# A change to a kernel

A Trainium2 kernel in Tile. Each change is traced through the code before it is run; then its result is given, and at the end why.

## The inputs

From the reference program:

~~~python
D_MODEL = 1024
BATCH = 1
SEQ = 512
DEPTH = 2
N_MIXERS = 2
N_POOL_LAYERS = (DEPTH + 1) // 2
N_ATTN_LAYERS = DEPTH // 2
ALPHA = (2.0 * DEPTH) ** 0.25
BETA = (8.0 * DEPTH) ** -0.25
LN_EPS = 1e-5
POOL_WINDOWS = (2, 4, 8, 16)
N_GROUPS = len(POOL_WINDOWS)
GROUP_W = D_MODEL // N_GROUPS
HEAD_DIM = 64
N_HEADS = D_MODEL // (2 * HEAD_DIM)
V_DIM = 2 * HEAD_DIM
D_ATTN = N_HEADS * V_DIM
Q_BLOCK = 128
NUM_BUCKETS = 32
MAX_EXACT = NUM_BUCKETS // 2
MAX_DISTANCE = 128
D_FF = ((int(math.ceil(8 * D_MODEL / 3)) + 255) // 256) * 256
kernel_name = "hybrid_pool_diffattn_deepnorm"
_drawn_inputs = setup_inputs
def setup_inputs(seed: int = 0) -> dict:
    key = jax.random.key(seed)
    ks = jax.random.split(key, 20)
    f32 = jnp.float32
    nrm = lambda k, s: jax.random.normal(k, s, f32)
    x = nrm(ks[0], (BATCH, SEQ, D_MODEL))
    pool_w = nrm(ks[1], (N_POOL_LAYERS, N_GROUPS, GROUP_W, GROUP_W)) * (GROUP_W ** -0.5) * BETA
    pool_scale = 1.0 + 0.02 * nrm(ks[2], (N_POOL_LAYERS, D_MODEL))
    w_qk = nrm(ks[3], (N_ATTN_LAYERS, D_MODEL, 2 * D_ATTN)) * (D_MODEL ** -0.5)
    w_v = nrm(ks[4], (N_ATTN_LAYERS, D_MODEL, D_ATTN)) * (D_MODEL ** -0.5) * BETA
    w_qkv = jnp.concatenate([w_qk, w_v], axis=-1)
    w_o = nrm(ks[5], (N_ATTN_LAYERS, D_ATTN, D_MODEL)) * (D_ATTN ** -0.5) * BETA
    lam_p = 0.1 * nrm(ks[6], (N_ATTN_LAYERS, 4, HEAD_DIM))
    subln_g = 1.0 + 0.02 * nrm(ks[7], (N_ATTN_LAYERS, V_DIM))
    rel_table = 0.5 * nrm(ks[8], (NUM_BUCKETS, N_HEADS))
    w_gate = nrm(ks[9], (DEPTH, D_MODEL, D_FF)) * (D_MODEL ** -0.5) * BETA
    w_up = nrm(ks[10], (DEPTH, D_MODEL, D_FF)) * (D_MODEL ** -0.5) * BETA
    w_down = nrm(ks[11], (DEPTH, D_FF, D_MODEL)) * (D_FF ** -0.5) * BETA
    ln_mix_g = 1.0 + 0.02 * nrm(ks[12], (DEPTH, D_MODEL))
    ln_mix_b = 0.02 * nrm(ks[13], (DEPTH, D_MODEL))
    ln_ffn_g = 1.0 + 0.02 * nrm(ks[14], (DEPTH, D_MODEL))
    ln_ffn_b = 0.02 * nrm(ks[15], (DEPTH, D_MODEL))
    return {"x": x, "pool_w": pool_w, "pool_scale": pool_scale, "w_qkv": w_qkv, "w_o": w_o,
            "lam_p": lam_p, "subln_g": subln_g, "rel_table": rel_table, "w_gate": w_gate,
            "w_up": w_up, "w_down": w_down, "ln_mix_g": ln_mix_g, "ln_mix_b": ln_mix_b,
            "ln_ffn_g": ln_ffn_g, "ln_ffn_b": ln_ffn_b}
def setup_inputs(seed=0):
    import zlib
    import numpy as np
    out = dict(_drawn_inputs(seed))
    spreads = {}
    factors = {'pool_scale': 8.0, 'subln_g': 8.0}
    for name, (base, spread) in spreads.items():
        noise = np.random.default_rng([zlib.crc32(name.encode()), seed]).standard_normal(out[name].shape)
        drawn = base * np.exp(spread * noise) if base else spread * noise
        out[name] = __import__('jax').numpy.asarray(drawn.astype(out[name].dtype))
    for name, factor in factors.items():
        out[name] = (out[name] * factor).astype(out[name].dtype)
    return out
~~~

## The kernel

This version passes the check below. Parts that the changes do not touch are left out, as marked.

~~~python
import math
from contextlib import ExitStack
import numpy as np
import concourse.bass as bass
import concourse.tile as tile
from concourse import mybir
from concourse._compat import with_exitstack
from concourse.masks import make_identity
F32 = mybir.dt.float32
F32R = mybir.dt.float32r
BF16 = mybir.dt.bfloat16
AF = mybir.ActivationFunctionType
ALU = mybir.AluOpType
P = 128
S = 512
D = 1024
# ... lines 17 to 19 left out
SB = S // P
FB = FF // P
# ... lines 22 to 24 left out
GW = D // 4
# ... lines 26 to 32 left out
LINE = 640
OFF = [0, 128, 384, 768]
AOFF = [896, 256, 640, 0]
AW = 1408
NSC = 1280
WARM = 6
WBUFS = 6
RAWS = 5
HALF = FB // 2
# ... lines 42 to 52 stand in the diff
    nc = tc.nc
    keep = ctx.enter_context(tc.tile_pool(name="keep", bufs=1))
    ps = ctx.enter_context(tc.tile_pool(name="ps", bufs=8, space=bass.MemoryType.PSUM))
    dram = ctx.enter_context(tc.tile_pool(name="dram", bufs=1, space=bass.MemoryType.DRAM))
    def bank(name):
        return ps.tile([P, 512], F32, tag="bank", name=name)
    xt = keep.tile([P, 2, 2, KB, 256], F32R, name="xt")
    def region(name):
        return keep.tile([P, 8192], F32R, tag="region", name=name)
    pooled = region("pooled").rearrange("p (i k t) -> p i k t", i=2, k=KB)
    ph, pl = pooled[:, 0], pooled[:, 1]
    def weight_pair(name):
        return tuple(
            keep.tile([P, 1024], F32R, tag=f"w{q}", name=f"{name}{q}", bufs=WBUFS) for q in "hl"
        )
    first_pair = weight_pair("pw0")
    res = keep.tile([P, SB, D], F32, name="res")
# ... lines 70 to 75 left out
    total = wall.shape[0] + EXTRA + SPARE
    shift = []
    sources = {}
    def fetch(upto):
        while fetched[0] < min(upto, total):
            c = fetched[0]
            raw = keep.tile([P, 1024], F32, tag="raw", name=f"raw{c}", bufs=RAWS)
            if c in sources and len(sources[c].shape) == 2:
                raws[c] = raw
                nc.sync.dma_start(out=raw, in_=sources[c])
            elif c in sources:
                src = sources[c]
                raws[c] = raw[:, : 512 * src.shape[1]]
                nc.sync.dma_start(out=raws[c].rearrange("p (j t) -> p j t", t=512), in_=src)
            else:
                raws[c] = raw
                nc.sync.dma_start(out=raw, in_=wall[c - sum(n for a, n in shift if c >= a)])
            fetched[0] += 1
    def split(dst_h, dst_l, src, scale=1.0, low=None):
        if scale != 1.0:
            nc.scalar.mul(dst_h, src, scale)
            nc.vector.scalar_tensor_tensor(
                dst_l, src, scale, dst_h.bitcast(F32), op0=ALU.mult, op1=ALU.subtract
# ... lines 99 to 102 left out
    def cast(upto):
# ... lines 104 to 109 left out
    def ready(upto, low=None):
# ... lines 111 to 121 left out
        nc.tensor.matmul(acc, ah, bh, start=start, stop=False)
        nc.tensor.matmul(acc, ah, bl, start=False, stop=False)
        nc.tensor.matmul(acc, al, bh, start=False, stop=stop)
# ... lines 125 to 142 left out
    def residual(s, d, acc, scale=ALPHA):
        z = res[:, s, d * 512 : (d + 1) * 512]
        nc.vector.scalar_tensor_tensor(z, z, scale, acc, op0=ALU.mult, op1=ALU.add)
# ... lines 146 to 162 left out
    def norm(n, s, done=None):
# ... lines 164 to 173 left out
        halves = [slice(d * 512, (d + 1) * 512) for d in range(2)]
# ... lines 175 to 183 left out
    def affine(n, s):
        z = res[:, s, :]
        gb = gbs[n]
        nc.vector.tensor_tensor(z, z, gb[:, 0, :], op=ALU.mult)
        nc.vector.tensor_tensor(z, z, gb[:, 1, :], op=ALU.add)
    turns = {}
    def turns_of(n, s):
        turns[n, s] = [bank(f"pt{n}_{s}_{i}") for i in range(2)]
        for kk in range(KB):
            nc.tensor.transpose(
                turns[n, s][kk // 4][:, kk % 4 * P : (kk % 4 + 1) * P],
                res[:, s, kk * P : (kk + 1) * P],
# ... lines 196 to 198 left out
    def save_quarters():
        t = keep.tile([P, 2, 4, 256], F32, tag="gb", name=f"saved{len(gbs)}")
        for i in range(2):
            saved[0, i] = t[:, i]
    def turned_half(n, s, i, pt, y=None):
        own = y is not None
        if (s // 2, i) in saved:
            y = saved[s // 2, i][:, :, s % 2 * P : s % 2 * P + P]
        elif not own:
            y = keep.tile([P, 4, P], F32, tag="y", name=f"y{n}_{s}_{i}", bufs=2)
        for k in range(4):
            kk = 4 * i + k
            src = pt[:, k * P : (k + 1) * P]
            g, b = (t[:, n, kk : kk + 1] for t in (gT, bT))
            if own:
                nc.vector.tensor_scalar(
                    y[:, k, :], src, scalar1=g, scalar2=b, op0=ALU.mult, op1=ALU.add
# ... lines 216 to 218 left out
        return y
    def split_turned(s, i, y):
        o = (s % 2) * P
        split(*(xt[:, s // 2, j, 4 * i : 4 * i + 4, o : o + P] for j in range(2)), y)
    def turned(n, s):
        for i, pt in enumerate(turns.pop((n, s))):
            split_turned(s, i, turned_half(n, s, i, pt))
    def turn(n, s):
        turns_of(n, s)
# ... lines 228 to 242 stand in the diff
            nc.gpsimd.dma_start(out=dst[:, c], in_=src[:, c], accum_op=ALU.add)
    def copy_in_dram(dst, src):
        nc.gpsimd.dma_start(out=dst, in_=src)
    def sums_of(b11, b12, b21, b22, t1, t3, t4, t2):
        for step in (
            ((copy_in_dram, t1, b11), (copy_in_dram, t3, b12)),
            ((add_in_dram, t1, b12), (add_in_dram, t3, b22)),
            ((copy_in_dram, t2, t1),),
            ((add_in_dram, t2, b22),),
            ((copy_in_dram, t4, t2),),
            ((add_in_dram, t4, b21),),
        ):
            for f, dst, src in step:
# ... lines 256 to 263 stand in the diff
        for i in range(0, len(chains), 2):
            for _ in zip(*chains[i : i + 2]):
                yield
    ctx.enter_context(tc.manual_schedule())
    with tc.tile_pool(name="pool", bufs=1) as pp:
        nc.scalar.preload_act_table_set("silu_and_others")
        scrow = pp.tile([1, D], F32, name="scrow")
        nc.scalar.dma_start(out=scrow, in_=pscale)
        d0 = pp.tile([16, 4, 16], F32, name="d0")
        nc.scalar.dma_start(out=d0, in_=first)
        for c in (slice(0, 512), slice(512, D)):
# ... lines 275 to 286 left out
        after = pp.tile([P, 144], F32, name="after")
# ... lines 288 to 306 left out
        for i, t in enumerate((lng, lnb)):
# ... lines 308 to 331 left out
        made = {(i, g): bank(f"pool{i}_{g}") for i in range(2) for g in range(4)}
# ... lines 333 to 362 left out
        def shares(half, s, source, a, b, o, first=False):
            for k in range(KB):
                g = k // 2
                c = (k % 2) * 256 + o
                mm(
# ... lines 368 to 372 left out
                    skip_group_check=True,
# ... lines 374 to 383 left out
        def mixed(s, *ds):
# ... lines 385 to 387 left out
            for g in [2 * d + i for d in ds for i in range(2)]:
                h, l = pw[g // 2]
                o = acc[g // 2][:, (g % 2) * GW : (g % 2 + 1) * GW]
                for k in range(2):
                    kk = 2 * g + k
                    c0 = (g % 2) * 512 + k * GW
# ... lines 394 to 459 left out
        second = pp.tile([P, 4, P], F32, name="second")
# ... lines 461 to 480 left out
        line = pp.tile([HEADS, LINE], F32, name="line")
# ... lines 482 to 489 left out
    ROWS = [slice(k, k + n) for k, n in PAIRS]
    def ffn(layer, late):
        n = 2 * layer + 1
        final = n == 2 * DEPTH - 1
        c0 = base[0]
        split_pairs = SPLIT[layer]
        early_sums = layer > 0
        c1 = c0 + 2 * FB + SPARE * layer
        w1 = c1 - (EXTRA + SPARE) * layer
        tt = nc.vector.tensor_tensor
        with tc.tile_pool(name=f"ffn{layer}", bufs=1) as fp:
            hid = fp.tile([P, FB, S], F32, name=f"hid{layer}")
            xs = region(f"xs{layer}").rearrange("p (m i k t) -> p m i k t", m=4, i=2, k=4)
            order = [k + j * HALF for k in range(HALF) for j in range(2)]
            tsum = tsums[layer]
            ssum = dram.tile([P, 2, 2, HALF, 256], F32, name=f"ssum{layer}")
            def block(i, b):
                if PAIRS[i][1] == 2:
                    return wall[w1 + 4 * i + b]
                return wall[w1 + 20 + b // 2][:, (b % 2) * 512 : (b % 2 + 1) * 512]
            items = [(p, i) for p in DOWN for i in range(len(PAIRS))]
            made, drops, prepared = {}, {}, [0, 0]
            fetched_items = [0]
            held = [fetched[0] - divided[0]]
            def fetch_item(j):
                p, i = items[j]
                w = 512 * PAIRS[i][1]
                t = keep.tile([P, 1024], F32, tag="raw", name=f"r{layer}_{j}", bufs=RAWS)[:, :w]
                src = {"P1": 0, "P2": 2, "Q3": 3}
                if p in src:
                    nc.sync.dma_start(out=t, in_=block(i, src[p]))
                else:
                    m = {"Q5": 0, "P6": 3, "P7": 1, "Q4": 2}[p]
                    nc.sync.dma_start(out=t, in_=tsum[m, i, :, :w])
                drops[j] = t
            def refill():
                while held[0] < RAWS:
                    if fetched[0] < c1:
                        fetch(fetched[0] + 1)
                    elif fetched_items[0] < len(items):
                        fetch_item(fetched_items[0])
                        fetched_items[0] += 1
# ... lines 532 to 547 stand in the diff
                    for w in (
                        "low 0, sum 1, cast 1, sum 4, cast 3, cast 4, low 1, sum 2, cast 2, low 3, "
                        "low 2, sum 6, cast 5, cast 6, low 4, low 5, low 6"
# ... lines 551 to 560 stand in the diff
                for d in pair if kind == "sum" else (c,):
                    uses[d] = (kind, j)
            halves = {j: parts[c0 + j] for j in range(divided[0] - c0)}
            finished = set(halves)
            while steps and steps[0][1] in finished:
                steps.pop(0)
            steps = [w for w in steps if w[1] not in finished]
            def advance(upto, strict=False):
                upto = min(upto, len(chunks))
                while not all(j in finished for j in range(upto)):
                    kind, j = steps.pop(1 if strict and steps[0][1] >= upto else 0)
                    c, pair = chunks[j]
                    refill()
                    t = raws[c]
                    if kind == "sum":
                        tt(t, raws[pair[0]], raws[pair[1]], op=ALU.add)
                    elif kind == "cast":
                        halves[j] = weight_pair(f"g{layer}_{j}")
                        nc.scalar.copy(halves[j][0], t)
                    else:
                        h, l = halves[j]
                        tt(l, t, h.bitcast(F32), op=ALU.subtract)
                        finished.add(j)
                    for d in set((c,) + pair):
                        if uses[d] == (kind, j):
                            raws.pop(d)
                            held[0] -= 1
            def ahead(upto):
                advance(upto)
                if upto > len(chunks):
                    prepare(upto - len(chunks), upto - len(chunks))
            def product(acc, j, lo, hi):
                h, l = halves[j]
                for k in range(KB):
                    mm3(
                        wide(acc, lo, hi),
                        (h[:, k * P : (k + 1) * P], l[:, k * P : (k + 1) * P]),
                        x_at(k, lo, hi),
                        k == 0,
                        k == KB - 1,
                    )
            def gated(f, pg, pu):
                sg = keep.tile([P, S], F32, tag="y", name=f"sg{layer}_{f}", bufs=2)
                nc.scalar.activation(sg, pg, AF.Silu)
                tt(hid[:, f, :], sg, pu, op=ALU.mult)
            def quarter(a, i, b):
                return xt[:, a, i, 4 * b : 4 * b + 4, :]
            def spare(row):
                return hid[:, row : row + 2, :].rearrange("p r (a t) -> p (r a) t", a=2)
            def sums_of_x():
                def high(m, t):
                    nc.scalar.copy(xs[:, m, 0], t)
                def low(m, t):
                    tt(xs[:, m, 1], t, xs[:, m, 0].bitcast(F32), op=ALU.subtract)
                if early_sums:
                    r0, r1, r2, r3 = (saved[a, i] for a in (1, 0) for i in range(2))
                    saved.clear()
                else:
                    r0, r1, r2, r3 = spare(4), spare(15), spare(6), spare(17)
                    for a, b, t in ((0, 0, r2), (0, 1, r3), (1, 0, r0), (1, 1, r1)):
                        tt(t, quarter(a, 0, b).bitcast(F32), quarter(a, 1, b).bitcast(F32), op=ALU.add)
                        if b:
# ... lines 623 to 641 stand in the diff
            rows_of = hid.rearrange("p (j k) t -> p j k t", j=2)
            def term_slice(k):
                return slice(k % 2 * 512, (k % 2 + 1) * 512)
            def load_terms(k):
                if k < HALF - 1:
                    c = w1 + 4 * (k // 2)
                    src = wall[c : c + 4][:, :, term_slice(k)].rearrange("(j r) p t -> p j r t", j=2)
                else:
                    src = wall[w1 + 20 : w1 + 22].rearrange("j p (r t) -> p j r t", r=2)
                if k % 2 == 0 and k < HALF - 1:
                    t = rows_of[:, :, 9:11, :]
                else:
                    t = keep.tile([P, 2, 2, 512], F32, tag="gb", name=f"b{layer}_{k}")
                for j in range(2):
                    nc.gpsimd.dma_start(out=t[:, j], in_=src[:, j])
                nc.gpsimd.dma_start(out=t[:, 0], in_=src[:, :, 1], accum_op=ALU.add)
                terms[k] = t
            def add_terms(k):
                if k < HALF - 1:
                    c = w1 + 4 * (k // 2)
                    src = wall[c : c + 4][:, :, term_slice(k)].rearrange("(j r) p t -> p j r t", j=2)
                else:
                    src = wall[w1 + 20 : w1 + 22].rearrange("j p (r t) -> p j r t", r=2)
                if k % 2 == 0 and k < HALF - 1:
                    t = rows_of[:, :, 9:11, :]
                else:
                    t = keep.tile([P, 2, 2, 512], F32, tag="gb", name=f"b{layer}_{k}")
# ... lines 669 to 671 left out
                yield
                q(out=t[:, 0], in_=src[:, :, 1], accum_op=ALU.add)
                q(out=t[:, 1, 0], in_=src[:, 0, 1], accum_op=ALU.add)
                yield
                q(out=t[:, 1, 0], in_=src[:, 1, 1], accum_op=ALU.add)
                yield
# ... lines 678 to 681 left out
                owed.append((dst[2], src[:, 1, 0]))
                yield
            owed = []
            def settle():
                for dst, src in owed:
                    nc.gpsimd.dma_start(out=dst, in_=src, accum_op=ALU.add)
# ... lines 688 to 708 left out
            behind = []
            def weight_sums():
                g = sum_terms(summed_rows[0])
                summed_rows[0] += 1
                next(g)
                behind.append(g)
            def sum_hidden(k):
                first, second = hid[:, k, :256], hid[:, k, 256:]
                a12, a22 = hid[:, k + HALF, :256], hid[:, k + HALF, 256:]
                u = fp.tile([P, 2, 256], F32, tag="u", name=f"u{layer}_{k}", bufs=1)
                v = fp.tile([P, 2, 2, 256], F32R, tag="v", name=f"v{layer}_{k}", bufs=2)
                tt(u[:, 0, :], first, second, op=ALU.subtract)
                tt(second, second, a22, op=ALU.subtract)
                tt(u[:, 1, :], a12, first, op=ALU.subtract)
                tt(u[:, 1, :], u[:, 1, :], second, op=ALU.add)
                yield
                nc.scalar.copy(v[:, :, 0, :], u)
                yield
                tt(v[:, :, 1, :], u, v[:, :, 0, :].bitcast(F32), op=ALU.subtract)
                yield
                nc.scalar.dma_start(out=ssum[:, :, :, k, :], in_=v.bitcast(F32))
            def catch_up():
                for g in list(behind):
                    if next(g, g) is g:
                        behind.remove(g)
            def split_item(j):
# ... lines 735 to 738 left out
                else:
                    h, l = (t[:, :w] for t in weight_pair(f"d{layer}_{j}"))
                split(h, l, drops.pop(j))
                made[j] = (h, l)
            def left(j):
# ... lines 744 to 746 left out
                t = xs[:, j // 2 % 4, :, o : o + m, :]
                if p in ("P7", "Q3"):
                    nc.gpsimd.dma_start(out=t.bitcast(F32), in_=ssum[:, 0 if p == "P7" else 1, :, r, :])
                else:
                    q = slice(r.start + HALF, r.stop + HALF)
                    src = {
                        "P1": hid[:, r, :256], "Q5": hid[:, r, 256:], "P6": hid[:, r, :256],
                        "P2": hid[:, q, :256], "Q4": hid[:, q, 256:],
                    }[p]
                    if p == "P6":
                        tt(src, hid[:, r, 256:], src, op=ALU.subtract)
                    split(t[:, 0], t[:, 1], src)
                made[j] += (t[:, 0], t[:, 1])
            def prepare(upto, lefts):
# ... lines 761 to 765 left out
                while prepared[1] < min(lefts, len(items)):
                    left(prepared[1])
                    prepared[1] += 1
            def plain(f):
                k = f // 2
                j = index[k] + 2 * (f % 2)
                a = (bank(f"g{layer}_{f}"), bank(f"u{layer}_{f}"))
                for i in range(2):
                    product(a[i], j + i, 0, S)
                    ahead(j + i + 5)
                    next(sums, None)
                    catch_up()
                gated(order[f], *a)
                if f % 2:
# ... lines 780 to 786 stand in the diff
                    "P2": [quarter(0, i, 1) for i in range(2)],
                    "Q4": [quarter(1, i, 1) for i in range(2)],
                }
                for m, p in enumerate(("Q5", "P6", "P7", "Q3")):
                    lefts[p] = [xs[:, m, i] for i in range(2)]
                rows = hid[:, k : k + HALF + 1 : HALF, :]
                first, second = rows[:, :, :256], rows[:, :, 256:]
# ... lines 794 to 806 stand in the diff
                        for kk in range(4):
                            c = slice((4 * f + kk) * P, (4 * f + kk + 1) * P)
                            for e, (w, x) in enumerate(((h, xh), (h, xl), (l, xh))):
                                nc.tensor.matmul(
                                    o, w[:, c], x[:, kk, :],
                                    start=p in ("P1", "Q5", "P2") and f + kk + e == 0,
                                    stop=p in ("Q4", "Q3", "P2") and (f, kk, e) == (1, 3, 2),
                                    skip_group_check=True,
                                )
                    acc = both(acc)
                    if p == "P1":
                        tiles[0] = tile_of(0)
                        nc.scalar.copy(both(tiles[0]), acc)
                    elif p == "Q5":
                        nc.scalar.copy(second, acc)
                    elif p == "P6":
                        nc.scalar.copy(first, acc)
                    elif p == "Q3":
                        tt(first, acc, first, op=ALU.subtract)
                    elif p == "P7":
                        tt(second, second, acc, op=ALU.subtract)
                    elif p == "P2":
                        tt(both(tiles[0]), acc, both(tiles[0]), op=ALU.add)
# ... lines 830 to 837 stand in the diff
                    if not early_sums and k == split_pairs[0] and p == "P1":
                        weight_sums()
                    if p == "P2":
                        nc.scalar.activation(tiles[0], tiles[0], AF.Silu)
                    elif p == "Q4":
                        tt(first, both(tiles[0]), first, op=ALU.mult)
                        tt(second, both(g1), second, op=ALU.mult)
                        if not early_sums and k < HALF - 1:
                            weight_sums()
# ... lines 847 to 900 stand in the diff
            load_gb(n - 1)
            while behind:
                catch_up()
            fetched[0] = divided[0] = c1 + FB
            def store(s, c):
                nc.sync.dma_start(out=out[s * P : (s + 1) * P, c], in_=res[:, s, c])
            def add_to(s, d, acc, scale=1.0, op=ALU.add):
                z = res[:, s, d * 512 : (d + 1) * 512]
                nc.vector.scalar_tensor_tensor(z, z, scale, acc, op0=ALU.mult, op1=op)
            def multiply(j, accs, which):
                p, i = items[j]
                wh, wl, h, l = made[j]
                first = p in ("P1", "Q5", "P2") and i == 0
                last = i == len(PAIRS) - 1
                m = PAIRS[i][1]
                for s in which:
                    for k in range(m):
                        r = slice(s * P, (s + 1) * P)
                        c = slice(k * 512, (k + 1) * 512)
                        for e, (x, y) in enumerate(((h, wh), (h, wl), (l, wh))):
                            nc.tensor.matmul(
                                accs[s], x[:, k, r], y[:, c],
                                start=first and k == 0 and e == 0,
                                stop=last and k == m - 1 and e == 2,
                                skip_group_check=True,
                            )
            def gained(s, d):
                c = slice(d * 512, (d + 1) * 512)
                tt(res[:, s, c], res[:, s, c], gbs[n - 1][:, 0, c], op=ALU.mult)
            def shifted(s, d):
                c = slice(d * 512, (d + 1) * 512)
                added = s < 2 or d == 1
                nc.vector.scalar_tensor_tensor(
                    res[:, s, c], gbs[n - 1][:, 1, c], ALPHA if added else 1.0, res[:, s, c],
                    op0=ALU.mult, op1=ALU.add,
                )
            gains = {
                ("P1", 1): [(0, 0)], ("P1", 3): [(1, 0)],
                ("Q5", 0): [(2, 1)], ("Q5", 1): [(3, 1)], ("P6", 3): [(0, 1)], ("P6", 4): [(1, 1)],
                ("P7", 3): [(2, 0)], ("P7", 4): [(3, 0)],
            }
            shifts = {
                ("Q3", 0): [(0, 1)], ("Q3", 1): [(1, 1)], ("Q3", 2): [(2, 1)], ("P7", 0): [(3, 1)],
                ("P7", 1): [(0, 0)], ("P7", 2): [(1, 0)], ("P7", 3): [(2, 0)], ("P7", 4): [(3, 0)],
            }
            tail = 5 if final else 3
            banks = {}
            done = store if final else None
            for p in DOWN:
                j0 = DOWN.index(p) * len(PAIRS)
                if p in ("P1", "Q5", "P2"):
                    banks[p] = [bank(f"{p}_{layer}_{s}") for s in range(2)]
                accs = banks[{"P1": "P1", "Q5": "Q5", "Q3": "Q5", "P2": "P2"}.get(p, "P1")]
# ... lines 954 to 1005 left out
    def attention(late):
        n = 2
        with tc.tile_pool(name="attn", bufs=1) as ap:
# ... lines 1009 to 1022 left out
            def scalars():
# ... lines 1024 to 1032 left out
                nc.vector.tensor_scalar(
                    nlam, le[:, 1:2], scalar1=le[:, 0:1], scalar2=-LAMBDA_INIT,
                    op0=ALU.subtract, op1=ALU.add,
                )
                nc.vector.tensor_scalar(
                    gcol, gcol, scalar1=1.0 - LAMBDA_INIT, scalar2=None, op0=ALU.mult
# ... lines 1039 to 1045 left out
            quads = {
                "P1": (0, 0), "Q3": (1, 1), "P2": (1, 0),
            }
            sums = {"Q5": 0, "P6": 1, "P7": 2, "Q4": 3}
            wsum = dram.tile([4, 3, P, 512], F32, name="wsum")
            def quad(r, d):
                return wall[cw + 3 * r : cw + 3 * r + 3][:, :, d * 512 : (d + 1) * 512]
            def outer_sums(h):
                for m, src, add in (
# ... lines 1055 to 1060 left out
                )[h]:
                    if add:
                        nc.gpsimd.dma_start(out=wsum[m], in_=src, accum_op=ALU.add)
# ... lines 1064 to 1067 left out
            for p in OUTER:
                if p == "P7":
                    places["plain"] = c
                    for h in (6, 7):
                        sources[c] = wall[cw + h].rearrange("p (j t) -> p j t", j=2)
                        c += 1
                places[p] = c
                q = wsum[sums[p]] if p in sums else quad(*quads[p])
                for a, b in ((0, 2), (2, 3)):
                    sources[c] = q[a:b].rearrange("j p t -> p j t")
# ... lines 1078 to 1086 stand in the diff
                c = where[0]
                where[0] += count
                return [weights(c + i) for i in range(count)]
            vs, vw, qk, soft, outs, mid, biases = {}, {}, {}, {}, {}, {}, {}
            started = {}
            def start_values(h, j):
                c, i = h // 2, h % 2
                if c not in vw:
                    vw[c] = take(2)
                if j == 0:
                    started[h] = bank(f"v{h}")
# ... lines 1098 to 1108 left out
            def values(h):
# ... lines 1110 to 1112 left out
                vh = ap.tile([P, 2, 256], F32R, tag="vh", name=f"vh{h}", bufs=3)
                vl = ap.tile([P, 2, 256], F32R, tag="vl", name=f"vl{h}", bufs=3)
# ... lines 1115 to 1119 left out
            def query(acc, w, lo, hi):
                wh, wl = w
                for k in range(KB):
                    mm3(
                        wide(acc, lo, hi),
                        (wh[:, k * P : (k + 1) * P], wl[:, k * P : (k + 1) * P]),
                        x_at(k, lo, hi),
# ... lines 1127 to 1151 left out
            def score_block(h, q):
                (qh, ql), (kh, kl) = qk[h, "q"], qk[h, "k"]
                mn, sm, _ = mid[h]
                w = (q + 1) * P
                wide = max(w, 256)
                accs = [bank(f"s{h}_{q}_{c}") for c in range(2)]
# ... lines 1158 to 1175 left out
            def combine(h, q):
                _, sm, w1 = mid[h]
# ... lines 1178 to 1244 left out
            def head_sums(j, rs):
                if not ysum:
                    ysum.append(keep.tile([P, 4, 2, 256], F32R, tag="gb", name="ysum"))
                tt = nc.vector.tensor_tensor
                t = keep.tile([P, 2, 256], F32, tag="y", name=f"hs{j}", bufs=2)
                first, second = kept[:, j, :256], kept[:, j, 256:]
# ... lines 1251 to 1295 left out
            sums = sums_ahead()
            load_gb(n - 1)
            load_bias(0)
            for h in range(HEADS):
# ... lines 1300 to 1316 left out
                next(sums, None)
                accs = [bank(f"{nm}{h}") for nm in "qk"]
                w = take(2)
                if h == 0:
                    query(accs[0], w[0], 0, 256)
                    late()
                    query(accs[1], w[1], 0, 256)
                ready(where[0] + 1)
                query(accs[0], w[0], 256 if h == 0 else 0, 512)
                split_query(h, "q", accs[0])
                if h > 0:
                    transposed(h - 1)
                query(accs[1], w[1], 256 if h == 0 else 0, 512)
                if h == 0:
                    split_query(h, "k", accs[1])
                    start_values(1, 0)
                ready(where[0] + (5 if h == HEADS - 1 else 2))
                if h > 0:
                    split_query(h, "k", accs[1])
                ready(where[0] + (6 if h == HEADS - 1 else 3))
                if h == HEADS - 1:
                    split_sums(0)
                if h > 0:
                    mix(h - 1)
# ... lines 1341 to 1346 stand in the diff
                combine(h, 1)
                score_block(h, 3)
                combine(h, 2)
            a = [bank(f"woA{s}") for s in range(2)]
            for s in range(2):
                outer("P1", s, a[s])
                z = res[:, s, :512]
                nc.vector.scalar_tensor_tensor(z, z, ALPHA, a[s], op0=ALU.mult, op1=ALU.add)
            combine(HEADS - 1, 3)
            last = HEADS - 1
            def added(s, d, acc, scale=1.0, op=ALU.add):
                z = res[:, s, d * 512 : (d + 1) * 512]
                nc.vector.scalar_tensor_tensor(z, z, scale, acc, op0=ALU.mult, op1=op)
            root(last - 1)
            c = [bank(f"woC{s}") for s in range(2)]
            for s in range(2):
                outer("Q5", s, c[s])
            ready(cw + 7)
            outer("P6", 0, a[0])
# ... lines 1366 to 1370 left out
            outer("P6", 1, a[1])
            scaled(last - 1)
            outer("Q3", 0, c[0])
            ready(cw + 9)
            for s in range(2):
                added(s, 1, a[s], ALPHA, ALU.subtract)
            ready(cw + 10)
            mix(last)
            outer("Q3", 1, c[1])
# ... lines 1380 to 1382 left out
            b = [bank(f"woB{s}") for s in range(2)]
            for s in range(2):
                outer("P2", s, b[s])
# ... lines 1386 to 1448 left out
def constants():
    i = np.arange(16)[:, None]
    t = np.arange(16)[None, :]
    first = np.zeros((16, 4, 16), np.float32)
# ... lines 1453 to 1461 left out
def layout(w):
# ... lines 1463 to 1468 left out
    def ffn(layer):
        g = cols(w["w_gate"][layer], P)
        u = cols(w["w_up"][layer], P)
        for k in range(HALF):
            f = [k, k + HALF]
            if k in SPLIT[layer]:
                halves = [m[f][:, :, h : h + 4] for m, h in ((g, 0), (u, 0), (u, 4), (g, 4))]
# ... lines 1476 to 1498 left out
def kernel(**inputs):
# ... lines 1500 to 1502 left out
    first, onehot = constants()
# ... lines 1504 to 1522 left out
    args = [
        nc.dram_tensor(n, a.shape, mybir.dt.from_np(a.dtype), kind="ExternalInput").ap()
        for n, a in arrays.items()
    ]
    args.append(nc.dram_tensor("out", (S, D), F32, kind="ExternalOutput").ap())
# ... lines 1528 to 1531 left out
~~~

## The check

Each version is built for the chip and then run in the instruction-level simulator with its race detector on. The run must end, and the outputs must be finite and agree with the reference within bounds. A version can fail by a data race, a semaphore race, a deadlock, NaN or inf, wrong values, a read of memory that it has not written, or a refusal by the build. The simulator fills memory that was never written with NaN and refuses most reads of bytes that still belong to an earlier tile. Tile gives a tile its slot at its first write; tiles of one tag take their slots in the order in which the code first writes them, while other ready work may be reordered; a deadlock over slots is found when the kernel is built. The race detector takes semaphore waits and drains, with what follows from them, as order. Queue order serves between TensorE's matmuls and transposes, except in the row-tile case below; on another engine it does not order a compute instruction's write after an earlier compute instruction's read, whatever the distance. It also counts as data races, when nothing orders them, two engines on one PSUM bank and 32-partition quadrant, reads included; two matmuls from different row tiles of one tiling mode into one bank and quadrant; and two Pool instructions in which different Q7 cores both read or both write the same 16 partitions, the cores being counted from each operand's start partition. A wait on an engine's compute instruction covers its earlier compute instructions. Most reads of SBUF or PSUM bytes last written under another tensor's name are refused, padding included.

## Change 1, to the kernel above

~~~diff
--- before.py
+++ after.py
@@ -42,11 +42,12 @@
 EXTRA = 8
 OUTER = ("P1", "Q5", "P6", "Q3", "P2", "P7", "Q4")
 DOWN = ("P1", "Q5", "P6", "Q3", "P7", "P2", "Q4")
-SPLIT = tuple(tuple(range(k, HALF)) for k in (2, 1))
-SPARE = 3
-AHEAD = 3
+SPLIT = tuple(tuple(range(k, HALF)) for k in (2, 0))
+SPARE = 9
+AHEAD = 2
 GATE = ("P1", "Q5", "P6", "Q3", "P7", "P2", "Q4")
-FIRST = ("P1", "P2", "P6", "Q5", "P7", "Q3", "Q4")
+FIRST = [(k, p) for k in range(3) for p in ("P1", "P2")]
+FIRST += [(k, p) for p in ("Q5", "P6", "P7", "Q3", "Q4") for k in range(3)]
 PAIRS = [(0, 2), (2, 2), (4, 2), (6, 2), (8, 2), (10, 1)]
 @with_exitstack
 def trunk(ctx, tc, x, wall, pscale, lam_p, subln, table, lng, lnb, first, onehot, out):
@@ -228,15 +229,14 @@
         turned(n, s)
     lines = dram.tile([HEADS, LINE], F32, name="lines")
     tsums = [dram.tile([4, len(PAIRS), P, 1024], F32, name=f"tsum{i}") for i in range(DEPTH)]
-    gsum = dram.tile([4, P, 1024], F32, name="gsum")
+    gsum = dram.tile([3, 4, P, 1024], F32, name="gsum")
     second_wall = wall.shape[0] - 3 * FB
-    def gate_blocks():
-        return [wall[second_wall + 4 + i] for i in range(4)]
-    def gate_piece(p):
-        b = gate_blocks()
-        return {
-            "P1": b[0], "P2": b[3], "Q3": b[2], "Q5": gsum[0], "P6": gsum[1], "P7": gsum[2], "Q4": gsum[3],
-        }[p]
+    def gate_blocks(k):
+        return [wall[second_wall + 4 * k + i] for i in range(4)]
+    def gate_piece(k, p):
+        b = gate_blocks(k)
+        made = {"Q5": 0, "P6": 1, "P7": 2, "Q4": 3}
+        return gsum[k, made[p]] if p in made else b[{"P1": 0, "P2": 3, "Q3": 2}[p]]
     def add_in_dram(dst, src):
         for j in range(2):
             c = slice(j * 512, (j + 1) * 512)
@@ -256,8 +256,10 @@
                 f(dst, src)
             yield
     def sums_ahead():
-        g11, g12, g22, g21 = gate_blocks()
-        chains = [sums_of(g11, g12, g21, g22, gsum[0], gsum[2], gsum[3], gsum[1])]
+        chains = []
+        for k in range(3):
+            g11, g12, g22, g21 = gate_blocks(k)
+            chains.append(sums_of(g11, g12, g21, g22, *(gsum[k, m] for m in (0, 2, 3, 1))))
         for i in range(AHEAD):
             c = wall.shape[0] - FB + 4 * i
             chains.append(sums_of(*(wall[c + j] for j in range(4)), *(tsums[1][m, i] for m in range(4))))
@@ -532,16 +534,26 @@
                     else:
                         return
                     held[0] += 1
-            chunks, index, steps = [], {}, []
+            chunks, index, place, steps = [], {}, {}, []
             def step(kind, j):
                 if kind == "cast" and steps and steps[-1][0] == "low":
                     steps.insert(len(steps) - 1, (kind, j))
                 else:
                     steps.append((kind, j))
-            for k in range(HALF):
+            def straight(c):
+                step("cast", len(chunks))
+                step("low", len(chunks))
+                chunks.append((c, ()))
+            if early_sums:
+                for j, w in enumerate(FIRST):
+                    place[w] = j
+                    straight(c0 + j)
+            for k in range(3 if early_sums else 0, HALF):
                 j0 = index[k] = len(chunks)
-                c = c0 + 4 * k + (SPARE if early_sums and k > 1 else 0)
-                if k in split_pairs and not (early_sums and k == 1):
+                c = c0 + 4 * k + (SPARE if early_sums else 0)
+                if k in split_pairs:
+                    for j, p in enumerate(GATE):
+                        place[k, p] = j0 + j
                     chunks += [(c, ()), (c, (c, c + 1)), (c, (c, c + 2)), (c + 2, ())]
                     chunks += [(c + 1, (c + 1, c + 2)), (c + 3, ()), (c, (c, c + 3))]
                     step("cast", j0)
@@ -551,10 +563,8 @@
                     ).split(", "):
                         steps.append((w[:-2], j0 + int(w[-1])))
                 else:
-                    for i in range(7 if k in split_pairs else 4):
-                        chunks.append((c + i, ()))
-                        step("cast", j0 + i)
-                        step("low", j0 + i)
+                    for i in range(4):
+                        straight(c + i)
             uses = {}
             for kind, j in steps:
                 c, pair = chunks[j]
@@ -623,19 +633,30 @@
                             yield
                 tt(r1, r0, r1, op=ALU.subtract)
                 high(0, r1)
+                yield
+                if early_sums:
+                    low(0, r1)
                 tt(r0, r2, r0, op=ALU.subtract)
-                high(2, r0)
-                yield
+                if not early_sums:
+                    high(2, r0)
+                    yield
                 tt(r2, r1, r2, op=ALU.subtract)
                 high(1, r2)
-                low(0, r1)
+                if early_sums:
+                    high(2, r0)
+                else:
+                    low(0, r1)
                 yield
+                if early_sums:
+                    low(1, r2)
+                    yield
                 tt(r3, r3, r2, op=ALU.add)
                 high(3, r3)
                 low(2, r0)
                 yield
-                low(1, r2)
-                yield
+                if not early_sums:
+                    low(1, r2)
+                    yield
                 low(3, r3)
                 yield
             terms = {}
@@ -780,7 +801,7 @@
                     behind.append(sum_hidden(k))
             def strassen(k):
                 names = {"P1": "A", "P6": "A", "P7": "A", "Q4": "A", "Q5": "C", "Q3": "C", "P2": "B"}
-                order_of = FIRST if early_sums and k == 1 else GATE
+                first_pairs = early_sums and k < 3
                 banks, tiles = {}, {}
                 lefts = {
                     "P1": [quarter(0, i, 0) for i in range(2)],
@@ -794,13 +815,15 @@
                 def both(t):
                     return t.rearrange("p (f t) -> p f t", f=2)
                 def tile_of(i):
+                    if first_pairs and i == 0:
+                        return hid[:, (6, 7, 17)[k], :]
                     return keep.tile([P, S], F32, tag="y", name=f"sg{layer}_{k}_{i}", bufs=2)
                 def run(p):
-                    j = order_of.index(p)
+                    j = place[k, p]
                     if names[p] not in banks:
                         banks[names[p]] = bank(f"{names[p]}{layer}_{k}")
                     acc = banks[names[p]]
-                    h, l = halves[index[k] + j]
+                    h, l = halves[j]
                     xh, xl = lefts[p]
                     for f in range(2):
                         o = acc[:, f * 256 : (f + 1) * 256]
@@ -830,8 +853,91 @@
                     else:
                         g1 = tile_of(1)
                         nc.scalar.activation(both(g1), acc, AF.Silu)
-                    if order_of is GATE or p not in FIRST[:2]:
-                        ahead(index[k] + j + 6)
+                    if j >= early:
+                        ahead(j + 6)
+                        catch_up()
+                        if early_sums:
+                            next(chain, None)
+                    if not early_sums and k == split_pairs[0] and p == "P1":
+                        weight_sums()
+                    if p == "P2":
+                        nc.scalar.activation(tiles[0], tiles[0], AF.Silu)
+                    elif p == "Q4":
+                        tt(first, both(tiles[0]), first, op=ALU.mult)
+                        tt(second, both(g1), second, op=ALU.mult)
+                        if not early_sums and k < HALF - 1:
+                            weight_sums()
+                        behind.append(sum_hidden(k))
+                return run
+            early = 6 if early_sums else 3
+            def plain(f):
+                k = f // 2
+                j = index[k] + 2 * (f % 2)
+                a = (bank(f"g{layer}_{f}"), bank(f"u{layer}_{f}"))
+                for i in range(2):
+                    product(a[i], j + i, 0, S)
+                    ahead(j + i + 5)
+                    next(sums, None)
+                    catch_up()
+                gated(order[f], *a)
+                if f % 2:
+                    behind.append(sum_hidden(k))
+            def strassen(k):
+                names = {"P1": "A", "P6": "A", "P7": "A", "Q4": "A", "Q5": "C", "Q3": "C", "P2": "B"}
+                first_pairs = early_sums and k < 3
+                banks, tiles = {}, {}
+                lefts = {
+                    "P1": [quarter(0, i, 0) for i in range(2)],
+                    "P2": [quarter(0, i, 1) for i in range(2)],
+                    "Q4": [quarter(1, i, 1) for i in range(2)],
+                }
+                for m, p in enumerate(("Q5", "P6", "P7", "Q3")):
+                    lefts[p] = [xs[:, m, i] for i in range(2)]
+                rows = hid[:, k : k + HALF + 1 : HALF, :]
+                first, second = rows[:, :, :256], rows[:, :, 256:]
+                def both(t):
+                    return t.rearrange("p (f t) -> p f t", f=2)
+                def tile_of(i):
+                    if first_pairs and i == 0:
+                        return hid[:, (6, 7, 17)[k], :]
+                    return keep.tile([P, S], F32, tag="y", name=f"sg{layer}_{k}_{i}", bufs=2)
+                def run(p):
+                    j = place[k, p]
+                    if names[p] not in banks:
+                        banks[names[p]] = bank(f"{names[p]}{layer}_{k}")
+                    acc = banks[names[p]]
+                    h, l = halves[j]
+                    xh, xl = lefts[p]
+                    for f in range(2):
+                        o = acc[:, f * 256 : (f + 1) * 256]
+                        for kk in range(4):
+                            c = slice((4 * f + kk) * P, (4 * f + kk + 1) * P)
+                            for e, (w, x) in enumerate(((h, xh), (h, xl), (l, xh))):
+                                nc.tensor.matmul(
+                                    o, w[:, c], x[:, kk, :],
+                                    start=p in ("P1", "Q5", "P2") and f + kk + e == 0,
+                                    stop=p in ("Q4", "Q3", "P2") and (f, kk, e) == (1, 3, 2),
+                                    skip_group_check=True,
+                                )
+                    acc = both(acc)
+                    if p == "P1":
+                        tiles[0] = tile_of(0)
+                        nc.scalar.copy(both(tiles[0]), acc)
+                    elif p == "Q5":
+                        nc.scalar.copy(second, acc)
+                    elif p == "P6":
+                        nc.scalar.copy(first, acc)
+                    elif p == "Q3":
+                        tt(first, acc, first, op=ALU.subtract)
+                    elif p == "P7":
+                        tt(second, second, acc, op=ALU.subtract)
+                    elif p == "P2":
+                        tt(both(tiles[0]), acc, both(tiles[0]), op=ALU.add)
+                    else:
+                        g1 = tile_of(1)
+                        nc.scalar.activation(both(g1), acc, AF.Silu)
+                    if j >= early:
+                        ahead(j + 6)
                         catch_up()
                         if early_sums:
                             next(chain, None)
@@ -847,54 +953,47 @@
                         behind.append(sum_hidden(k))
                 return run
             early = 2 if early_sums else 3
+            sums = sums_of_x()
             if early_sums:
                 for i in range(2):
                     saved[1, i] = spare(4 + 11 * i)
-                run = strassen(1)
-            accs = [(bank(f"g{layer}_{f}"), bank(f"u{layer}_{f}")) for f in range(early)]
-            if early_sums:
                 chain = all_terms()
+                runs = [strassen(k) for k in range(3)]
+                for j, (k, p) in enumerate(FIRST):
+                    runs[k](p)
+                    if j < 2:
+                        advance(5 + j, True)
+                        late[0, j]()
+                    if j == 1:
+                        nc.scalar.preload_act_table_set("silu_and_others")
+                    if 2 <= j < early:
+                        advance(j + 3, True)
+                    if j in (3,4,5,8,10):
+                        next(sums)
             else:
+                accs = [(bank(f"g{layer}_{f}"), bank(f"u{layer}_{f}")) for f in range(early)]
                 load_terms(0)
                 load_terms(1)
-            sums = sums_of_x()
-            for lo in (0, 256):
-                for f in range(early):
-                    for i in range(2):
-                        product(accs[f][i], 2 * f + i, lo, lo + 256)
-                        if early_sums and not lo and not f and i:
-                            advance(5, True)
-                        if not lo and (f, i) in late:
-                            late[f, i]()
-                        if not lo and f + i:
-                            advance(6, True)
-                            if early_sums:
-                                if not f:
-                                    nc.scalar.preload_act_table_set("silu_and_others")
-                                elif i:
-                                    next(sums)
-                            else:
+                for lo in (0, 256):
+                    for f in range(early):
+                        for i in range(2):
+                            product(accs[f][i], 2 * f + i, lo, lo + 256)
+                            if not lo and (f, i) in late:
+                                late[f, i]()
+                            if not lo and f + i:
+                                advance(6, True)
                                 next(sums, None)
-                    if lo:
-                        advance(2 * f + (8 if early_sums else 6))
-                        gated(order[f], *accs[f])
-                        catch_up()
-                        next(sums, None)
-                        if not early_sums and f < 2:
-                            weight_sums()
-                        if f == 1:
-                            behind.append(sum_hidden(0))
-                if early_sums and not lo:
-                    for p in FIRST[:2]:
-                        run(p)
-                        next(sums, None)
-            if early_sums:
-                for p in FIRST[2:]:
-                    run(p)
-                    next(sums, None)
-            else:
+                        if lo:
+                            advance(2 * f + 6)
+                            gated(order[f], *accs[f])
+                            catch_up()
+                            next(sums, None)
+                            if f < 2:
+                                weight_sums()
+                            if f == 1:
+                                behind.append(sum_hidden(0))
                 plain(early)
-            for k in range(2, HALF):
+            for k in range(3 if early_sums else 2, HALF):
                 run = strassen(k)
                 for p in GATE:
                     run(p)
@@ -1078,9 +1177,8 @@
                     c += 1
             assert c == cw + HEADS + EXTRA
             shift.append((c, EXTRA))
-            c += 4
-            for p in FIRST:
-                sources[c] = gate_piece(p)
+            for k, p in FIRST:
+                sources[c] = gate_piece(k, p)
                 c += 1
             shift.append((c, SPARE))
             def take(count):
@@ -1341,6 +1439,7 @@
                 next(sums, None)
                 start_scores(h)
                 score_block(h, 0)
+                next(sums, None)
                 score_block(h, 1)
                 combine(h, 0)
                 score_block(h, 2)
~~~

### Trace

1. Hunks in order.
 - Constants: `SPLIT` becomes (2, 0) starts, `SPARE` 3→9, `AHEAD` 3→2, and `FIRST` becomes 21 (k, p) pairs.
 - `gsum` gains a leading dimension of 3; `gate_blocks` and `gate_piece` take k.
 - `sums_ahead` has 5 chains instead of 4.
 - Chunk table: `place` and `straight` are added; layer 1 lists 21 chunks first.
 - `sums_of_x`: highs and lows are reordered for layer 1.
 - `strassen`: chunk from `place`, `tiles[0]` in hid rows 6, 7, 17 for the first pairs, gate `j >= early`. `plain` and `strassen` are defined twice.
 - Driver: layer 1 runs `FIRST` over three runs; layer 0 keeps its loops.
 - `sources` follow `FIRST`; attention gets one more `next(sums, None)` per head.

2. Do the chunk counts agree? D_FF is 2816, so FB = 22 and HALF = 11. Layer 1 has 21 chunks plus 8 pairs of 4, which is 53. `c1 = c0 + 2 * FB + SPARE * layer` gives c0 + 53. Pair 3 starts at c0 + 12 + 9 = c0 + 21. In `fetch`, c0 + 21 minus 8 minus 9 is 12 blocks into layer 1's wall, which is pair 3. `w1` subtracts the same 17. The counts agree.

3. Are the three pairs laid out as split blocks? `if k in SPLIT[layer]` in `layout` now holds for k = 0, 1, 2 of layer 1. `gate_blocks(k)` reads `second_wall + 4 * k + i`. P1, P2 and Q3 take blocks 0, 3 and 2, and the sums keep indices (0, 2, 3, 1). Each piece is a 2-D [P, 1024], so `fetch` takes its first branch.

4. Are all sums written in code before they are fetched? Five chains form three groups of six steps, 18 in all. The printed calls include three `next(sums, None)` per head, 24 over 8 heads, so the generator is exhausted in the sixth head. The first gsum chunk is c0 + 6, fetched after that.

5. What value does `early` have? The inserted text sets `early = 6 if early_sums else 3`, but the old line `early = 2 if early_sums else 3` still follows the second `strassen`. The closures read the last value, so layer 1 has 2. Then `if 2 <= j < early` never fires, and `ahead(j + 6)`, `catch_up()` and `next(chain, None)` run from j = 2.

6. Do weight slots survive that? At j = 0 strict `advance(5, True)` makes pair 4; at j = 1, pair 5. At j = 2 the matmuls on pair 2 come first, then `ahead(8)` casts 6, 7 and 8. Cast 8 reuses pair 2's slot, whose last reader has been issued. At j = 20, `ahead(26)` casts 26 over 20 likewise. This holds for six slots.

7. Are the x sums ready? Steps run at j = 3, 4, 5, 8, 10, and the layer-1 branch has five yields. Step 1: high 0. Step 2: low 0, high 1, high 2. Step 3: low 1. Step 4: high 3, low 2. Step 5: low 3. Q5 starts at 6, P6 at 9, P7 at 12, Q3 at 15, so each read follows its write. The in-place differences keep their old order. P1 and P2 use only token half 0; `late[0, 0]` and `late[0, 1]` are called at j = 0 and 1 (their bodies are left out).

8. Do hid rows collide? Saved quarters use 4, 5, 15, 16; term buffers 9, 10, 20, 21; results of k = 0..2 rows 0, 1, 2, 11, 12, 13. Rows 6, 7 and 17 are free until pairs 6 and 7, long after Q4 of pair 2.

9. PSUM: A0, B0, A1, B1, A2, B2, C0, C1 make eight banks. C2 is ninth, and B0 has been drained by `tt(both(tiles[0]), acc, ...)` at j = 1. P1 starts a bank at f = 0 only; the f = 1 columns have cleared bits and overwrite, as the Trainium skill's PSUM page states. A and C keep accumulating in their own banks, and readers lie between queue-ordered matmuls under Tile's dependencies.

10. Tag "gb": the chain may reach `b1_5`, an odd term, before sums steps 4 and 5 read r2 and r3 in the saved gb tile. How many yields a term has is partly left out. The printed accumulating writes are DMAs of the Pool queue, while the pending reads are on VectorE and ScalarE, and none of those reads is seen to need the later Pool work. No cycle shows here, only a stall.

11. Next, `behind`. Formerly a `sum_hidden` was appended with several `catch_up` calls before the next one; now Q4 of k = 0, 1, 2 are consecutive at j = 18, 19, 20. Does `u` with `bufs=1` survive? Trips:
 - j = 18: `catch_up` finds nothing, then g0 is appended.
 - j = 19: g0 step 1 writes u0 on VectorE; g1 is appended.
 - j = 20: g0 step 2 copies u0 to v0 on ScalarE; g1 step 1 issues `tt(u[:, 0, :], first, second, op=ALU.subtract)` into u1; g2 is appended.
 - j = 21: g0 step 3 issues `tt(v[:, :, 1, :], u, ...)`, the last read of u0; g1 step 2; g2 step 1 writes u2.

12. u1 needs the only slot of tag "u", which u0 holds until its last accessor, the subtraction of g0 step 3. Both are VectorE instructions, and the code issues the u1 write one `catch_up` earlier. The kernel is under `tc.manual_schedule()`. If VectorE keeps the written order, u1's write waits for a release that can only follow a later instruction in the same queue: a cycle. The Trainium skill's PSUM page calls VectorE's queue strict FIFO, so the chip cannot step round it. Only a builder that lifts the ready subtraction ahead would escape.

13. Was this met in the passing code? Layer 0: g0 is appended at f = 1, then one `catch_up` at f = 2 and two in `plain(3)` before g1 is appended; g0 has done step 3 before g1 starts. Later pairs are seven `catch_up` calls apart. Only the new order overlaps two generators. Tag "v" with two slots is sound: v2's first write comes at g2 step 2, after g0's closing DMA has been issued in the preceding trip.

14. The remaining "y" tiles: `tile_of(1)` of the first pairs is consumed inside its own Q4, so two slots suffice.

15. Weighing: indices, sums, banks and weight slots agree. The stale `early` moves work earlier without breaking a visible dependence. The single-slot `u` tile is asked for again before its last reader on the same engine, so the forecast is a slot deadlock at build, with a pass possible only if VectorE work is reordered under the manual schedule.

Verdict before the run: it deadlocks (chance of passing: 23 in 100).

### Result

The version deadlocked.

~~~text
DeadlockException: Deadlock detected!
Tile u1_1_7391 (needed by I-7393, InstTensorTensor from kernel.py::741) is waiting for a slot of tag 'u' of pool 'ffn1' (bufs=1); all of that tag's slots are held by u1_0_7348.
Tile raw136_7463 (needed by I-7464, InstDMACopy from kernel.py::93) is waiting for a slot of tag 'raw' of pool 'keep' (bufs=5); all of that tag's slots are held by raw129_7102, raw132_7208, raw133_7241, raw134_7316, raw135_7426.
If the tiles on a line above must be live at the same time, raise bufs= for their tag or give some of them another tag.
  line 1627, in kernel: with tile.TileContext(nc) as tc:
~~~

## Trying a fix

Steps 11 and 12 found it: `u1_0` holds the one slot of tag 'u' in pool `ffn1` (bufs=1) while `u1_1` asks for it. `raw136` likely follows, its slots' readers being queued behind that write. Advancing one `behind` generator at a time in layer 1 needs no extra slot.

~~~diff
--- before.py
+++ after.py
@@ -750,5 +750,5 @@
                 nc.scalar.dma_start(out=ssum[:, :, :, k, :], in_=v.bitcast(F32))
             def catch_up():
-                for g in list(behind):
+                for g in behind[:1] if early_sums else list(behind):
                     if next(g, g) is g:
                         behind.remove(g)
~~~

Each layer-1 `sum_hidden` takes four trips, so g0 reads `u` for the last time before g1 writes it. Three generators need twelve trips, from j = 19 to 30, and later pairs add one per seven trips, so the backlog clears; the closing `while behind` drains the rest. Layer 0 is unchanged. Nothing grows in memory. The stale `early` stays harmless by the trace. The risk is a second fault in the reordered layer-1 work, hidden by the first. Chance of passing: 76 in 100.

The patched version passed the check.

The run confirms that advancing one `behind` generator at a time in layer 1 removes the deadlock; the patched version was not run on a chip. It cures the fault. In layer 1 it also keeps apart steps that could share a trip, such as a closing DMA and the next generator's first step. The second `strassen` and the stale `early = 2 if early_sums else 3` stay, so the change's `early` of 6 never takes effect.

## Why change 1 failed

The deciding rule is that, on an engine whose instructions keep the written order, the last read of the tile that holds a tag's only slot must come ahead of the next tile's first write, which waits for that slot. It comes from the code's `bufs=1` under `tc.manual_schedule()`, with the message. In the passing kernel the appends lay far enough apart that each generator had made its last read of `u` before the next one started.

On a chip. The build stops while the instructions are being ordered, so no program exists and nothing reaches a chip.

The trace in hindsight. The trace's forecast was right and for the right cause; steps 11 and 12 decided it. Step 13 is false in "Only the new order overlaps two generators": in layer 0 `sum_hidden(0)` has taken three steps when `sum_hidden(1)` is appended, so its closing DMA falls in the `catch_up` that starts the next; no `u` read remains by then. Step 13 also misplaces g0's closing DMA: by the trips of step 11 it is issued at j = 22, the same trip as g2 step 2 and not the preceding one, but ahead of it in the list, so the conclusion on tag "v" stands. Step 6 is incomplete: at j = 20 `ahead(26)` needs "low 4", which follows "cast 6", so chunk 27 is cast too, over chunk 21, whose matmuls come at j = 21. That wait crosses engines; the patched version keeps it and passes. Step 10 rested on left-out yields; the patched version starts the chain just as early and passes. Step 4's order against the fetch was partly assumed.

To carry over. When a change makes several step-wise generators start on consecutive trips, lay their steps out trip by trip. Wherever a first write must wait for a slot of its tag, check that the last use of the tile in that slot neither stands behind that write in the same queue nor waits for something that does.
